# A change to a kernel

A Trainium2 kernel in Tile. Each change is traced through the code before it is run; then its result is given, and at the end why.

## The inputs

From the reference program:

~~~python
D_MODEL = 1024
BATCH = 1
SEQ = 2048
DEPTH = 1
CHUNK = 64
Q_BLOCK = 128
EPS = 1e-6
SB_HEADS = 8
SB_HEAD_DIM = 64
SB_WIDTH = SB_HEADS * SB_HEAD_DIM
MLA_HEADS = 8
MLA_NOPE_DIM = 64
MLA_ROPE_DIM = 32
MLA_V_DIM = 64
MLA_Q_LORA = 384
MLA_KV_LORA = 256
MLA_QK_DIM = MLA_NOPE_DIM + MLA_ROPE_DIM
MLA_WIDTH = MLA_HEADS * MLA_V_DIM
ROPE_THETA = 10000.0
N_BRANCH = 2
IN_SPLIT_SIZES = (SB_WIDTH, SB_WIDTH, SB_WIDTH, SB_WIDTH,
                  MLA_Q_LORA, MLA_KV_LORA, MLA_ROPE_DIM, MLA_WIDTH,
                  N_BRANCH * D_MODEL)
IN_COLS = sum(IN_SPLIT_SIZES)
kernel_name = "hybrid_stickbreaking_mla_gated_block"
_drawn_inputs = setup_inputs
def setup_inputs(seed: int = 0) -> dict:
    key = jax.random.key(seed)
    ks = jax.random.split(key, 16)
    f32 = jnp.float32
    def nrm(k, shape, fan_in):
        return jax.random.normal(k, shape, f32) * (fan_in ** -0.5)
    def gain(k, n):
        return 1.0 + 0.01 * jax.random.normal(k, (DEPTH, n), f32)
    return {
        "x": jax.random.normal(ks[0], (BATCH, SEQ, D_MODEL), f32),
        "norm_in_g": gain(ks[1], D_MODEL),
        "w_in": nrm(ks[2], (DEPTH, D_MODEL, IN_COLS), D_MODEL),
        "b_gate": 0.1 * jax.random.normal(ks[3], (DEPTH, N_BRANCH * D_MODEL), f32),
        "q_norm_g": gain(ks[4], MLA_Q_LORA),
        "w_q_up": nrm(ks[5], (DEPTH, MLA_Q_LORA, MLA_HEADS * MLA_QK_DIM), MLA_Q_LORA),
        "kv_norm_g": gain(ks[6], MLA_KV_LORA),
        "w_kv_up": nrm(ks[7], (DEPTH, MLA_KV_LORA, MLA_HEADS * (MLA_NOPE_DIM + MLA_V_DIM)), MLA_KV_LORA),
        "w_o_sb": nrm(ks[8], (DEPTH, SB_WIDTH, D_MODEL), SB_WIDTH),
        "w_o_mla": nrm(ks[9], (DEPTH, MLA_WIDTH, D_MODEL), MLA_WIDTH),
        "w_out": nrm(ks[10], (DEPTH, D_MODEL, D_MODEL), D_MODEL),
        "norm_f_g": 1.0 + 0.01 * jax.random.normal(ks[11], (D_MODEL,), f32),
    }
def setup_inputs(seed=0):
    import zlib
    import numpy as np
    out = dict(_drawn_inputs(seed))
    spreads = {}
    factors = {'norm_in_g': 8.0, 'b_gate': 7.292, 'q_norm_g': 8.0, 'kv_norm_g': 8.0, 'norm_f_g': 5.653}
    for name, (base, spread) in spreads.items():
        noise = np.random.default_rng([zlib.crc32(name.encode()), seed]).standard_normal(out[name].shape)
        drawn = base * np.exp(spread * noise) if base else spread * noise
        out[name] = __import__('jax').numpy.asarray(drawn.astype(out[name].dtype))
    for name, factor in factors.items():
        out[name] = (out[name] * factor).astype(out[name].dtype)
    return out
~~~

## The kernel

This version passes the check below. Parts that the changes do not touch are left out, as marked.

~~~python
from contextlib import ExitStack
import numpy as np
import concourse.bass as bass
import concourse.tile as tile
from concourse import mybir
F32 = mybir.dt.float32
F16 = mybir.dt.float16
AF = mybir.ActivationFunctionType
ALU = mybir.AluOpType
AX = mybir.AxisListType
P = 128
S = 2048
D = 1024
NB = S // P
KD = D // P
H = 8
WB = 384
EPS = 1e-6
HS = 2.0 ** 10
WS = 2.0 ** 14
PS = 2.0 ** 14
QS = 2.0 ** -20
TINY = 1e-30
NEG = -3.0e38
PLAN = [16] * 8 + [10] * 8
def block_kernel(tc, x, norm_in_g, w_in, w_ck, b_gate, q_norm_g, w_q_up, kv_norm_g, w_kv_up,
                 w_o_sb, w_o_mla, w_out, norm_f_g, rope, out):
    nc = tc.nc
    V, A, G, T, SP = nc.vector, nc.scalar, nc.gpsimd, nc.tensor, nc.sync
    with ExitStack() as ctx:
        const = ctx.enter_context(tc.tile_pool(name="const", bufs=1))
        big = ctx.enter_context(tc.tile_pool(name="big", bufs=1))
        sm = ctx.enter_context(tc.tile_pool(name="sm", bufs=6))
        dram = ctx.enter_context(tc.tile_pool(name="dram", bufs=1, space=bass.MemoryType.DRAM))
        qk_d = [dram.tile([P, NB, 6, 128], F16, name=f"qkd{b}") for b in range(H // 2)]
        v_d = [dram.tile([P, NB, 2, 128], F16, name=f"vd{b}") for b in range(H // 2)]
        mq_d = [dram.tile([P, NB, 4, 3, 128], F16, name=f"mqd{g}") for g in range(2)]
        mk_d = dram.tile([P, NB, H + 1, 128], F16, name="mkd")
        mv_d = dram.tile([P, NB, H, 128], F16, name="mvd")
        o_d = dram.tile([P, NB, 1024], F32, name="od")
        g_d = [dram.tile([P, 3072], F32, name=f"gd{i}") for i in range(NB)]
        g_in = const.tile([P, KD], F32, name="g_in")
        g_q = const.tile([P, 3], F32, name="g_q")
        g_kv = const.tile([P, 2], F32, name="g_kv")
        rp = const.tile([P, NB, 64], F32, name="rp")
        mhalf = const.tile([P, 1], F32, name="mhalf")
        SP.dma_start(out=g_in, in_=norm_in_g)
        SP.dma_start(out=g_q, in_=q_norm_g)
        SP.dma_start(out=g_kv, in_=kv_norm_g)
        SP.dma_start(out=rp, in_=rope)
        V.memset(mhalf, -0.5)
        def abs_of(g, n, name):
            a = const.tile([P, n], F32, name=name)
            V.tensor_scalar(out=a, in0=g, scalar1=-1.0, scalar2=None, op0=ALU.mult)
            V.tensor_tensor(out=a, in0=a, in1=g, op=ALU.max)
            return a
        ag_in = abs_of(g_in, KD, "ag_in")
        ag_q = abs_of(g_q, 3, "ag_q")
        ag_kv = abs_of(g_kv, 2, "ag_kv")
        def inv_rms(ssq, c1, c0, f):
            V.tensor_scalar(out=f, in0=ssq, scalar1=c1, scalar2=c0, op0=ALU.mult, op1=ALU.add)
            G.tensor_tensor(out=f, in0=f, in1=mhalf, op=ALU.pow)
        def scale_from_max(am, m):
            V.tensor_reduce(out=m, in_=am, axis=AX.X, op=ALU.max)
            G.partition_all_reduce(m, m, P, bass.bass_isa.ReduceOp.max)
            V.tensor_scalar(out=m, in0=m, scalar1=TINY, scalar2=None, op0=ALU.max)
        def prep_w(src, kk, n, g, ag, name):
            m = const.tile([P, 1], F32, name=f"m_{name}")
            am = sm.tile([P, KD], F32, name="am", tag="am")
            kh = 4 if kk == 8 else kk
            st = []
            for k0 in range(0, kk, kh):
                s = wst.tile([P, 4 * WB], F32, name="wf", tag="wf")[:, 0:kh * n].rearrange("p (k c) -> p k c", c=n)
                SP.dma_start(out=s, in_=src[:, k0:k0 + kh, :])
                V.tensor_reduce(out=am[:, k0:k0 + kh], in_=s, axis=AX.X, op=ALU.max, apply_absolute_value=True)
                st.append(s)
            V.tensor_tensor(out=am[:, 0:kk], in0=am[:, 0:kk], in1=ag, op=ALU.mult)
            scale_from_max(am[:, 0:kk], m)
            gs = sm.tile([P, KD], F32, name="gs", tag="gs")
            rm = sm.tile([P, 1], F32, name="rm", tag="rm")
            V.reciprocal(out=rm, in_=m)
            V.tensor_scalar(out=gs[:, 0:kk], in0=g, scalar1=rm, scalar2=WS, op0=ALU.mult, op1=ALU.mult)
            hi = wst.tile([P, 8 * WB], F16, name="wh", tag="wh")[:, 0:kk * n].rearrange("p (k c) -> p k c", c=n)
            lo = wst.tile([P, 8 * WB], F16, name="wl", tag="wl")[:, 0:kk * n].rearrange("p (k c) -> p k c", c=n)
            for k in range(kk):
                s = st[k // kh][:, k % kh, :]
                A.activation(out=hi[:, k, :], in_=s, func=AF.Copy, scale=gs[:, k:k + 1])
                V.scalar_tensor_tensor(out=lo[:, k, :], in0=s, scalar=gs[:, k:k + 1], in1=hi[:, k, :],
                                       op0=ALU.mult, op1=ALU.subtract)
            return hi, lo, m
        def split(src, scale, hi, lo):
            A.activation(out=hi, in_=src, func=AF.Copy, scale=scale)
            V.scalar_tensor_tensor(out=lo, in0=src, scalar=scale, in1=hi, op0=ALU.mult, op1=ALU.subtract)
        def gemm(ps, xh, xl, wh, wl, kk, first=True, last=True):
            for k in range(kk):
                T.matmul(out=ps, lhsT=xh(k), rhs=wh(k), start=(k == 0), stop=False)
                T.matmul(out=ps, lhsT=xh(k), rhs=wl(k), start=False, stop=False)
                T.matmul(out=ps, lhsT=xl(k), rhs=wh(k), start=False, stop=(k == kk - 1))
        with ExitStack() as actx:
            wst = actx.enter_context(tc.tile_pool(name="wst", bufs=2))
            psum = actx.enter_context(tc.tile_pool(name="psum", bufs=2, space=bass.MemoryType.PSUM))
            un = actx.enter_context(tc.tile_pool(name="un", bufs=3))
            kvp = actx.enter_context(tc.tile_pool(name="kvp", bufs=3))
            rows = actx.enter_context(tc.tile_pool(name="rows", bufs=2))
            one = actx.enter_context(tc.tile_pool(name="one", bufs=1))
            def ps_mm():
                return psum.tile([P, 512], F32, name="mm", tag="mm")
            def ps_z():
                return psum.tile([P, 1024], F32, name="z", tag="z")
            def ps_av():
                return psum.tile([P, 512], F32, name="av", tag="av")
            hT = big.tile([P, 2 * KD, S], F16, name="hT", tag="big")
            junk = one.tile([P, 384], mybir.dt.bfloat16, name="junk")
            def u_tile():
                return un.tile([P, 1032], F32, name="U", tag="U")
            def b_tile():
                return un.tile([P, 1032], F32, name="B", tag="B")
            def hl_tile(n):
                return un.tile([P, 2048], F16, name="hl", tag="hl", bufs=2)[:, 0:2 * n]
            for i in range(NB):
                xt = b_tile()[:, 0:1024]
                SP.dma_start(out=xt, in_=x[i * P:(i + 1) * P, :])
                hl = hl_tile(1024)
                ssq = sm.tile([P, 1], F32, name="ssq", tag="ssq")
                f = sm.tile([P, 1], F32, name="f", tag="f")
                A.activation(out=u_tile()[:, 0:1024], in_=xt, func=AF.Square, accum_out=ssq)
                inv_rms(ssq, HS ** -2 / D, EPS * HS ** -2, f)
                split(xt, f, hl[:, 0:1024], hl[:, 1024:2048])
                SP.dma_start_transpose(out=hT[:, :, i * P:(i + 1) * P], in_=hl)
            def proj(ps, i, wh, wl):
                gemm(ps, lambda k: hT[:, k, i * P:(i + 1) * P], lambda k: hT[:, KD + k, i * P:(i + 1) * P],
                     lambda k: wh[:, k, :], lambda k: wl[:, k, :], KD)
            def sb_prep(hp):
                wh, wl, m = prep_w(w_in[hp], KD, WB, g_in, ag_in, f"sb{hp}")
                zc = const.tile([P, 1], F32, name=f"zc{hp}")
                nzc = const.tile([P, 1], F32, name=f"nzc{hp}")
                of = const.tile([P, 1], F32, name=f"of{hp}")
                V.tensor_scalar(out=zc, in0=m, scalar1=m, scalar2=2.0 ** -11, op0=ALU.mult, op1=ALU.mult)
                V.tensor_scalar(out=nzc, in0=zc, scalar1=-1.0, scalar2=None, op0=ALU.mult)
                V.tensor_scalar(out=of, in0=m, scalar1=2.0 ** -4 / PS, scalar2=None, op0=ALU.mult)
                return wh, wl, zc, nzc, of
            def sb_project(hp, pre):
                wh, wl = pre[0:2]
                for i in range(NB):
                    ps = ps_mm()[:, 0:WB]
                    proj(ps, i, wh, wl)
                    r = rows.tile([P, 1536], F16, name="r", tag="r", bufs=3)
# ... lines 148 to 151 left out
                    rt = rows.tile([P, 12, 128], F16, name="rt", tag="rt", bufs=3)
                    SP.dma_start_transpose(out=rt[:, 0:6, :], in_=r[:, 256:1024])
                    SP.dma_start(out=qk_d[hp][:, i], in_=rt[:, 0:6, :])
                    SP.dma_start(out=v_d[hp][:, i].rearrange("p b e -> p (b e)"), in_=r[:, 0:256])
                    yield
            def av_chunk(av, hl, vt, blk0, n, first, last):
                nb = n // P
                t = un.tile([P, 16, 128], F16, name="hlT", tag="hlT", bufs=2)
                SP.dma_start_transpose(out=t[:, 0:2 * nb, :], in_=hl)
                for j in range(nb):
                    T.matmul(out=av[:, 0:128], lhsT=t[:, j, :], rhs=vt[blk0 // 8][:, blk0 % 8 + j, :],
                             start=(first and j == 0), stop=False)
                    T.matmul(out=av[:, 0:64], lhsT=t[:, nb + j, :], rhs=vt[blk0 // 8][:, blk0 % 8 + j, 0:64],
                             start=False, stop=(last and j == nb - 1))
            def o_group(col):
                cur = {}
                def put(av, f, i):
                    if i % 4 == 0:
                        cur["t"] = kvp.tile([P, 4, 64], F32, name="ot", tag="ot", bufs=2)
                    o = cur["t"][:, i % 4, :]
                    A.activation(out=o, in_=av[:, 64:128], func=AF.Copy, scale=f)
                    V.scalar_tensor_tensor(out=o, in0=av[:, 0:64], scalar=f, in1=o, op0=ALU.mult, op1=ALU.add)
                    if i % 4 == 3:
                        SP.dma_start(out=o_d[:, i - 3:i + 1, col:col + 64], in_=cur["t"])
                return put
            def kv_tiles(ks, vs):
                kt, vt = [], []
                for src, dst, nm in ((ks, kt, "kt"), (vs, vt, "vt")):
                    for a in range(2):
                        t = kvp.tile([P, 8, 128], F16, name=nm, tag=nm, bufs=3)
                        SP.dma_start(out=t, in_=src[:, 8 * a:8 * a + 8, :])
                        dst.append(t)
                return kt, vt
            def chunks(i):
                L = S - i * P
                return [(0, L)] if i >= 8 else [(0, L - 1024), (L - 1024, 1024)]
            def scores(z, kt, stats, b0, n, extra=None):
                subs = [(s, min(512, n - s)) for s in range(0, n, 512)]
                mats = [(st, kt) for st in stats] + ([extra] if extra else [])
                for a, (st, mv) in enumerate(mats):
                    half, o = mv[b0 // 8], b0 % 8
                    for s, c in subs:
                        T.matmul(out=z[:, s:s + c], lhsT=st,
                                 rhs=half[:, o + s // P:o + (s + c) // P, :].rearrange("p a b -> p (a b)"),
                                 start=(a == 0), stop=(a == len(mats) - 1))
            def sb_units(h, pre):
# ... lines 198 to 200 left out
                for i in range(NB):
                    if i % 4 == 0:
                        qt4 = kvp.tile([P, 4, 3, 128], F16, name="qt", tag="qt", bufs=2)
# ... lines 204 to 209 left out
                    for ci, (c0, n) in enumerate(cks):
                        z = ps_z()
                        scores(z, kt, [qt[:, 0:128], qt[:, 128:256]], i + c0 // P, n)
                        U, B = u_tile(), b_tile()
# ... lines 214 to 234 left out
            def normed_ct(i, wh, wl, n, nk, m24, m14, cdim):
                ps = ps_mm()[:, 0:n]
                proj(ps, i, wh, wl)
                ssq = sm.tile([P, 1], F32, name="ssq", tag="ssq")
                f = sm.tile([P, 1], F32, name="f", tag="f")
                A.activation(out=junk[:, 0:cdim], in_=ps[:, 0:cdim], func=AF.Square, scale=m24, accum_out=ssq)
                inv_rms(ssq, 1.0 / cdim, EPS, f)
                V.tensor_tensor(out=f, in0=f, in1=m14, op=ALU.mult)
                c = rows.tile([P, 768], F16, name="c", tag="c")
                split(ps[:, 0:cdim], f, c[:, 0:cdim], c[:, cdim:2 * cdim])
                ct = rows.tile([P, 6, 128], F16, name="ct", tag="ct")
                SP.dma_start_transpose(out=ct[:, 0:2 * nk, :], in_=c[:, 0:2 * cdim])
                return ps, ct
            def scaled(m, e, name):
                t = const.tile([P, 1], F32, name=name)
                V.tensor_scalar(out=t, in0=m, scalar1=e, scalar2=None, op0=ALU.mult)
                return t
            def rotate(ps3, i, res):
                a = ps3.shape[1]
                t = sm.tile([P, 4, 32], F32, name="rt1", tag="rt1", bufs=2)[:, 0:a, :]
                c = rp[:, i, 0:32].unsqueeze(1).broadcast_to([P, a, 32])
                s0 = rp[:, i, 32:48].unsqueeze(1).broadcast_to([P, a, 16])
                s1 = rp[:, i, 48:64].unsqueeze(1).broadcast_to([P, a, 16])
                V.tensor_tensor(out=res, in0=ps3, in1=c, op=ALU.mult)
                V.tensor_tensor(out=t[:, :, 0:16], in0=ps3[:, :, 16:32], in1=s0, op=ALU.mult)
                V.tensor_tensor(out=t[:, :, 16:32], in0=ps3[:, :, 0:16], in1=s1, op=ALU.mult)
                V.tensor_tensor(out=res, in0=res, in1=t, op=ALU.add)
            def prep_up(w, kk, n, g, ag, name):
                wv = w.rearrange("(k p) e -> p k e", p=P)
                m = const.tile([P, 1], F32, name=f"m_{name}")
                am = sm.tile([P, KD], F32, name="am", tag="am")
                hn = n // 2
                st = []
                for c in range(2):
                    s = wst.tile([P, 4 * WB], F32, name="wf", tag="wf")[:, 0:kk * hn].rearrange("p (k c) -> p k c", c=hn)
                    SP.dma_start(out=s, in_=wv[:, :, c * hn:(c + 1) * hn])
                    V.tensor_reduce(out=am[:, c * kk:(c + 1) * kk], in_=s, axis=AX.X, op=ALU.max,
                                    apply_absolute_value=True)
                    V.tensor_tensor(out=am[:, c * kk:(c + 1) * kk], in0=am[:, c * kk:(c + 1) * kk], in1=ag, op=ALU.mult)
                    st.append(s)
                scale_from_max(am[:, 0:2 * kk], m)
                gs = sm.tile([P, KD], F32, name="gs", tag="gs")
                rm = sm.tile([P, 1], F32, name="rm", tag="rm")
                V.reciprocal(out=rm, in_=m)
                V.tensor_scalar(out=gs[:, 0:kk], in0=g, scalar1=rm, scalar2=WS, op0=ALU.mult, op1=ALU.mult)
                hi = wst.tile([P, 8 * WB], F16, name="wh", tag="wh")[:, 0:kk * n].rearrange("p (k c) -> p k c", c=n)
                lo = wst.tile([P, 8 * WB], F16, name="wl", tag="wl")[:, 0:kk * n].rearrange("p (k c) -> p k c", c=n)
                for c in range(2):
                    for k in range(kk):
                        split(st[c][:, k, :], gs[:, k:k + 1], hi[:, k, c * hn:(c + 1) * hn], lo[:, k, c * hn:(c + 1) * hn])
                return hi, lo, m
            def up(ct, nk, uh, ul, hn):
                z = ps_z()
                for c in range(2):
                    gemm(z[:, c * 512:c * 512 + hn], lambda k: ct[:, k, :], lambda k: ct[:, nk + k, :],
                         lambda k: uh[:, k, c * hn:(c + 1) * hn], lambda k: ul[:, k, c * hn:(c + 1) * hn], nk)
                return z
            def mq_prep():
                wh, wl, mcq = prep_w(w_in[4], KD, 384, g_in, ag_in, "cq")
                uh, ul, mq = prep_up(w_q_up, 3, 768, g_q, ag_q, "qu")
                m24, m14 = scaled(mcq, 2.0 ** -24, "cq24"), scaled(mcq, 2.0 ** -14, "cq14")
                return wh, wl, uh, ul, mq, m24, m14
            def mq_project(pre):
                wh, wl, uh, ul, mq, m24, m14 = pre
                for i in range(NB):
                    _, ct = normed_ct(i, wh, wl, 384, 3, m24, m14, 384)
                    z = up(ct, 3, uh, ul, 384)
                    for g in range(2):
                        zg = z[:, g * 512:g * 512 + 384].rearrange("p (h c) -> p h c", h=4)
                        r = rows.tile([P, 1536], F16, name="r", tag="r", bufs=3)
                        rv = r.rearrange("p (h c) -> p h c", h=4)
                        split(zg[:, :, 0:64], QS, rv[:, :, 0:64], rv[:, :, 64:128])
                        V.tensor_copy(out=rv[:, :, 128:256].rearrange("p h (l c) -> p h l c", l=2),
                                      in_=rv[:, :, 0:128].rearrange("p h (l c) -> p h l c", l=2)[:, :, ::-1, :])
                        rr = sm.tile([P, 4, 32], F32, name="rr", tag="rr", bufs=2)
                        rotate(zg[:, :, 64:96], i, rr)
                        rb = rr.unsqueeze(2).broadcast_to([P, 4, 2, 32])
                        rh = rv[:, :, 256:320].rearrange("p h (l c) -> p h l c", l=2)
                        rl = rv[:, :, 320:384].rearrange("p h (l c) -> p h l c", l=2)
                        A.copy(out=rh, in_=rb)
                        V.tensor_tensor(out=rl, in0=rb, in1=rh, op=ALU.subtract)
                        rt = rows.tile([P, 12, 128], F16, name="rt", tag="rt", bufs=3)
                        SP.dma_start_transpose(out=rt, in_=r)
                        SP.dma_start(out=mq_d[g][:, i].rearrange("p h a c -> p (h a) c"), in_=rt)
                    yield
            def mk_prep(mq):
                wh, wl, mck = prep_w(w_ck, KD, 288, g_in, ag_in, "ck")
                uh, ul, mkv = prep_up(w_kv_up, 2, 1024, g_kv, ag_kv, "kvu")
                m24, m14 = scaled(mck, 2.0 ** -24, "ck24"), scaled(mck, 2.0 ** -14, "ck14")
                mk = const.tile([P, 1], F32, name="mk")
                rmk = const.tile([P, 1], F32, name="rmk")
                fkn = const.tile([P, 1], F32, name="fkn")
                fkr = const.tile([P, 1], F32, name="fkr")
                V.tensor_tensor(out=mk, in0=mck, in1=mkv, op=ALU.max)
                V.reciprocal(out=rmk, in_=mk)
                V.tensor_scalar(out=fkn, in0=mkv, scalar1=rmk, scalar2=QS, op0=ALU.mult, op1=ALU.mult)
                V.tensor_scalar(out=fkr, in0=mck, scalar1=rmk, scalar2=None, op0=ALU.mult)
                mzc = const.tile([P, 1], F32, name="mzc")
                V.tensor_scalar(out=mzc, in0=mk, scalar1=mq, scalar2=float(2.0 ** -8 / np.sqrt(96.0)),
                                op0=ALU.mult, op1=ALU.mult)
                mof = scaled(mkv, 2.0 ** -4 / PS, "mof")
                return wh, wl, uh, ul, m24, m14, fkn, fkr, mzc, mof
            def mk_project(pre):
                wh, wl, uh, ul, m24, m14, fkn, fkr = pre[0:8]
                for i in range(NB):
                    ps, ct = normed_ct(i, wh, wl, 288, 2, m24, m14, 256)
                    r = rows.tile([P, 1536], F16, name="r", tag="r", bufs=3)
                    rr = sm.tile([P, 4, 32], F32, name="rr", tag="rr", bufs=2)
# ... lines 343 to 352 left out
                    rvt = rows.tile([P, 1536], F16, name="r", tag="r", bufs=3)[:, 0:1024].rearrange("p (h l c) -> p h l c", h=8, l=2)
                    split(zv[:, :, 1, :], QS, rvt[:, :, 0, :], rvt[:, :, 1, :])
                    rt = rows.tile([P, 12, 128], F16, name="rt", tag="rt", bufs=3)
# ... lines 356 to 359 left out
            m3 = one.tile([P, NB, 128], F16, name="m3")
            def mla_units(h, pre):
                mzc, mof = pre[8:10]
                if h == 0:
                    SP.dma_start(out=m3, in_=mk_d[:, :, 8, :])
                kt, vt = kv_tiles(mk_d[:, :, h, :], mv_d[:, :, h, :])
                put = o_group(512 + h * 64)
                for i in range(NB):
                    if i % 4 == 0:
                        qt4 = kvp.tile([P, 4, 3, 128], F16, name="qt", tag="qt", bufs=2)
                        SP.dma_start(out=qt4.rearrange("p i a c -> p i (a c)"),
                                     in_=mq_d[h // 4][:, i:i + 4, h % 4].rearrange("p i a c -> p i (a c)"))
                    qt = qt4[:, i % 4].rearrange("p a c -> p (a c)")
                    av = ps_av()
                    cks = chunks(i)
                    mx = sm.tile([P, 4], F32, name="mx", tag="mx")
                    ls = sm.tile([P, 2], F32, name="ls", tag="ls")
                    G.memset(mx, NEG)
                    zs = []
                    for ci, (c0, n) in enumerate(cks):
                        z = ps_z()
                        scores(z, kt, [qt[:, 0:128], qt[:, 128:256]], i + c0 // P, n, (qt[:, 256:384], [m3[:, 0:8, :], m3[:, 8:16, :]]))
                        Z = u_tile() if ci == 0 else b_tile()
                        lo_c = 64 if ci == 0 else 0
                        if ci == 0:
                            G.memset(Z[64:128, 0:64], NEG)
                            V.tensor_scalar(out=Z[0:64, 0:64], in0=z[0:64, 0:64], scalar1=mzc[0:64], scalar2=None,
                                            op0=ALU.mult, op1=ALU.max, accum_out=mx[0:64, 2:3])
                        V.tensor_scalar(out=Z[:, lo_c:n], in0=z[:, lo_c:n], scalar1=mzc, scalar2=None,
                                        op0=ALU.mult, op1=ALU.max, accum_out=mx[:, ci:ci + 1])
                        zs.append(Z)
                    nb = sm.tile([P, 1], F32, name="nb", tag="nb")
                    V.tensor_reduce(out=nb, in_=mx, axis=AX.X, op=ALU.max, negate=True)
                    for ci, (c0, n) in enumerate(cks):
                        Z = zs[ci]
                        A.activation(out=Z[:, 0:n], in_=Z[:, 0:n], func=AF.Exp, bias=nb, accum_out=ls[:, ci:ci + 1])
                        hl = hl_tile(n)
                        hi, lo = hl[:, 0:n], hl[:, n:2 * n]
                        A.activation(out=hi, in_=Z[:, 0:n], func=AF.Copy, scale=PS)
                        V.scalar_tensor_tensor(out=lo, in0=Z[:, 0:n], scalar=PS, in1=hi,
                                               op0=ALU.mult, op1=ALU.subtract)
                        av_chunk(av, hl, vt, i + c0 // P, n, ci == 0, ci == len(cks) - 1)
                    f = sm.tile([P, 1], F32, name="fo", tag="fo")
                    if len(cks) == 2:
                        V.tensor_tensor(out=ls[:, 0:1], in0=ls[:, 0:1], in1=ls[:, 1:2], op=ALU.add)
                    V.reciprocal(out=f, in_=ls[:, 0:1])
                    V.tensor_tensor(out=f, in0=f, in1=mof, op=ALU.mult)
                    put(av, f, i)
                    yield
            def gate_prep(b):
                c0 = b * WB
                wh, wl, m = prep_w(w_in[5 + b], KD, WB, g_in, ag_in, f"gt{b}")
                mf = scaled(m, 2.0 ** -24, f"gt24{b}")
                bc = max(0, 1024 - c0)
                bt = None
                if bc < WB:
                    bt = wst.tile([P, WB], F32, name="bt", tag="bt")
                    SP.dma_start(out=bt[:, bc:WB], in_=b_gate[0:1, c0 + bc - 1024:c0 + WB - 1024].broadcast_to([P, WB - bc]))
                return wh, wl, mf, bc, bt, c0
            def gate_project(pre):
                wh, wl, mf, bc, bt, c0 = pre
                for i in range(NB):
                    ps = ps_mm()[:, 0:WB]
                    proj(ps, i, wh, wl)
                    go = rows.tile([P, WB], F32, name="go", tag="go")
                    if bc > 0:
                        A.activation(out=go[:, 0:min(bc, WB)], in_=ps[:, 0:min(bc, WB)], func=AF.Copy, scale=mf)
                    if bc < WB:
                        V.scalar_tensor_tensor(out=go[:, bc:WB], in0=ps[:, bc:WB], scalar=mf, in1=bt[:, bc:WB],
                                               op0=ALU.mult, op1=ALU.add)
                    SP.dma_start(out=g_d[i][:, c0:c0 + WB], in_=go)
                    yield
            pre = {}
            def dense(kind, b=0):
                def prepare():
                    if kind == "sb":
                        pre[kind, b] = sb_prep(b)
                    elif kind == "mq":
                        pre[kind, b] = mq_prep()
                    elif kind == "mk":
                        pre[kind, b] = mk_prep(pre["mq", 0][4])
                    else:
                        pre[kind, b] = gate_prep(b)
                def project():
                    f = {"sb": lambda p: sb_project(b, p), "mq": mq_project, "mk": mk_project, "g": gate_project}[kind]
                    return f(pre[kind, b])
                return prepare, project
            blocks = [dense("sb", b) for b in range(4)] + [dense("mq"), dense("mk")] + [dense("g", b) for b in range(8)]
            def dense_stream():
                blocks[0][0]()
                for j, (_, project) in enumerate(blocks):
                    for i, _ in enumerate(project()):
                        if i == 2 and j + 1 < len(blocks):
                            blocks[j + 1][0]()
                        yield
            ds = dense_stream()
            def advance(n):
                for _ in range(n):
                    next(ds, None)
            advance(NB)
            plan = PLAN
# ... lines 461 to 470 left out
            def tail_scale(ws, name):
                m = const.tile([P, 1], F32, name=f"m_{name}")
                am = const.tile([P, 8], F32, name=f"am_{name}")
                V.memset(am, 0.0)
                j = 0
                for w in ws:
                    wv = w.rearrange("(k p) e -> p k e", p=P)
                    for k in range(wv.shape[1]):
                        s = wst.tile([P, 4 * WB], F32, name="wf", tag="wf")[:, 0:1024]
                        SP.dma_start(out=s, in_=wv[:, k, :])
                        V.tensor_reduce(out=am[:, j:j + 1], in_=s, axis=AX.X, op=ALU.max, apply_absolute_value=True)
                        j += 1
                scale_from_max(am, m)
                r = const.tile([P, 1], F32, name=f"r_{name}")
                V.reciprocal(out=r, in_=m)
                V.tensor_scalar(out=r, in0=r, scalar1=WS, scalar2=None, op0=ALU.mult)
                return m, r
            m_o, r_o = tail_scale([w_o_sb, w_o_mla], "wo")
            m_w, r_w = tail_scale([w_out], "wout")
            mow = const.tile([P, 1], F32, name="mow")
            V.tensor_scalar(out=mow, in0=m_o, scalar1=m_w, scalar2=2.0 ** -56, op0=ALU.mult, op1=ALU.mult)
            WHL = big.tile([P, 32, 1024], F16, name="WHL", tag="big")
            WH, WL = WHL[:, 0:16, :], WHL[:, 16:32, :]
            k0 = 0
            for w, r in ((w_o_sb, r_o), (w_o_mla, r_o), (w_out, r_w)):
                wv = w.rearrange("(k p) e -> p k e", p=P)
                for k in range(wv.shape[1]):
                    s = wst.tile([P, 4 * WB], F32, name="wf", tag="wf")[:, 0:1024]
                    SP.dma_start(out=s, in_=wv[:, k, :])
                    split(s, r, WH[:, k0, :], WL[:, k0, :])
                    k0 += 1
        with tc.tile_pool(name="tl", bufs=3, reuse_waits="tile") as tp, \
                tc.tile_pool(name="tps", bufs=8, space=bass.MemoryType.PSUM, reuse_waits="tile") as tps:
            gf = tp.tile([P, D], F32, name="gf", bufs=1)
            junk = tp.tile([P, D], mybir.dt.bfloat16, name="junk2", bufs=1)
            SP.dma_start(out=gf, in_=norm_f_g.broadcast_to([P, D]))
            def token_split(u, name):
                am = sm.tile([P, 1], F32, name=f"am{name}", tag=f"am{name}")
                r = sm.tile([P, 1], F32, name=f"r{name}", tag=f"r{name}")
                V.tensor_reduce(out=am, in_=u, axis=AX.X, op=ALU.max, apply_absolute_value=True)
                V.tensor_scalar(out=am, in0=am, scalar1=TINY, scalar2=None, op0=ALU.max)
                V.reciprocal(out=r, in_=am)
                V.tensor_scalar(out=r, in0=r, scalar1=PS, scalar2=None, op0=ALU.mult)
                hl = tp.tile([P, 2048], F16, name=f"hl{name}", bufs=2)
                split(u, r, hl[:, 0:1024], hl[:, 1024:2048])
                ut = tp.tile([P, 16, 128], F16, name=f"ut{name}", bufs=2)
                SP.dma_start_transpose(out=ut, in_=hl)
                return ut, am
            for i in range(NB):
                gt = tp.tile([P, 3072], F32, name="gt")
                ot = tp.tile([P, 1024], F32, name="ot2")
                xt = tp.tile([P, 1024], F32, name="xt", bufs=4)
                SP.dma_start(out=gt, in_=g_d[i])
                SP.dma_start(out=ot, in_=o_d[:, i, :])
                SP.dma_start(out=xt, in_=x[i * P:(i + 1) * P, :])
                V.tensor_tensor(out=ot, in0=ot, in1=gt[:, 0:1024], op=ALU.mult)
                A.activation(out=gt, in_=gt, func=AF.Sigmoid)
                V.tensor_tensor(out=ot, in0=ot, in1=gt[:, 0:1024], op=ALU.mult)
                ut, am1 = token_split(ot, "a")
                for br in range(2):
                    for n in range(2):
                        z = tps.tile([P, 512], F32, name="y", bufs=6)
# ... lines 533 to 540 left out
                f = sm.tile([P, 1], F32, name="fy", tag="fy")
                V.tensor_scalar(out=f, in0=am2, scalar1=am1, scalar2=mow, op0=ALU.mult, op1=ALU.mult)
                xo = xt
                for n in range(2):
                    ps = tps.tile([P, 512], F32, name="yo", bufs=2)
                    gemm(ps, lambda k: mt[:, k, :], lambda k: mt[:, 8 + k, :],
                         lambda k: WH[:, 8 + k, n * 512:(n + 1) * 512],
                         lambda k: WL[:, 8 + k, n * 512:(n + 1) * 512], 8)
                    V.scalar_tensor_tensor(out=xo[:, n * 512:(n + 1) * 512], in0=ps, scalar=f,
                                           in1=xt[:, n * 512:(n + 1) * 512], op0=ALU.mult, op1=ALU.add)
                ssq = sm.tile([P, 1], F32, name="ssq", tag="ssq")
                fi = sm.tile([P, 1], F32, name="f", tag="f")
                A.activation(out=junk, in_=xo, func=AF.Square, accum_out=ssq)
                inv_rms(ssq, 1.0 / D, EPS, fi)
                V.scalar_tensor_tensor(out=xo, in0=xo, scalar=fi, in1=gf, op0=ALU.mult, op1=ALU.mult)
                SP.dma_start(out=out[i * P:(i + 1) * P, :], in_=xo)
def _rope_rows():
    half = 16
    inv = (np.float32(10000.0) ** (-np.arange(half, dtype=np.float32) / np.float32(half))).astype(np.float32)
    ang = np.arange(S, dtype=np.float32)[:, None] * inv[None, :]
    c, s = np.cos(ang), np.sin(ang)
    t = np.concatenate([c, c, -s, s], axis=1).astype(np.float32) * np.float32(QS)
    return np.ascontiguousarray(t[::-1].reshape(NB, P, 64).transpose(1, 0, 2))
def kernel(x, norm_in_g, w_in, b_gate, q_norm_g, w_q_up, kv_norm_g, w_kv_up,
# ... lines 565 to 567 left out
    def cols(g):
        return np.ascontiguousarray(np.asarray(g).reshape(-1, P).T)
    def rowblock(a):
        return a.reshape(KD, P, -1).transpose(1, 0, 2)
# ... lines 572 to 594 left out
    for name, a in ins:
        a = np.ascontiguousarray(a)
        arrays[f"in_{name}_dram"] = a
        args.append(nc.dram_tensor(f"in_{name}_dram", a.shape, mybir.dt.from_np(a.dtype), kind="ExternalInput").ap())
    args.append(nc.dram_tensor("out_0_dram", (S, D), F32, kind="ExternalOutput").ap())
# ... lines 600 to 605 left out
~~~

## The check

Each version is built for the chip and then run in the instruction-level simulator with its race detector on. The run must end, and the outputs must be finite and agree with the reference within bounds. A version can fail by a data race, a semaphore race, a deadlock, NaN or inf, wrong values, a read of memory that it has not written, or a refusal by the build. The simulator fills memory that was never written with NaN and refuses most reads of bytes that still belong to an earlier tile. Tile gives a tile its slot at its first write; tiles of one tag take their slots in the order in which the code first writes them, while other ready work may be reordered; a deadlock over slots is found when the kernel is built.

## Change 1, to the kernel above

~~~diff
--- before.py
+++ after.py
@@ -49,22 +49,28 @@
         SP.dma_start(out=g_kv, in_=kv_norm_g)
         SP.dma_start(out=rp, in_=rope)
         V.memset(mhalf, -0.5)
-        def abs_of(g, n, name):
-            a = const.tile([P, n], F32, name=name)
-            V.tensor_scalar(out=a, in0=g, scalar1=-1.0, scalar2=None, op0=ALU.mult)
-            V.tensor_tensor(out=a, in0=a, in1=g, op=ALU.max)
+        def largest_square(g, n, name):
+            a = const.tile([P, 1], F32, name=name)
+            t = const.tile([P, n], F32, name=name + "t")
+            V.tensor_tensor(out=t, in0=g, in1=g, op=ALU.mult)
+            V.tensor_reduce(out=a, in_=t, axis=AX.X, op=ALU.max)
             return a
-        ag_in = abs_of(g_in, KD, "ag_in")
-        ag_q = abs_of(g_q, 3, "ag_q")
-        ag_kv = abs_of(g_kv, 2, "ag_kv")
+        g2_in = largest_square(g_in, KD, "g2_in")
+        g2_q = largest_square(g_q, 3, "g2_q")
+        g2_kv = largest_square(g_kv, 2, "g2_kv")
+        wjunk = const.tile([P, 4 * WB], mybir.dt.bfloat16, name="wjunk")
         def inv_rms(ssq, c1, c0, f):
             V.tensor_scalar(out=f, in0=ssq, scalar1=c1, scalar2=c0, op0=ALU.mult, op1=ALU.add)
             G.tensor_tensor(out=f, in0=f, in1=mhalf, op=ALU.pow)
-        def scale_from_max(am, m):
-            V.tensor_reduce(out=m, in_=am, axis=AX.X, op=ALU.max)
+        def bound_of(ss, g2, m, rm):
+            V.tensor_reduce(out=m, in_=ss, axis=AX.X, op=ALU.add)
+            if g2 is not None:
+                V.tensor_tensor(out=m, in0=m, in1=g2, op=ALU.mult)
             G.partition_all_reduce(m, m, P, bass.bass_isa.ReduceOp.max)
             V.tensor_scalar(out=m, in0=m, scalar1=TINY, scalar2=None, op0=ALU.max)
-        def prep_w(src, kk, n, g, ag, name):
+            G.tensor_tensor(out=rm, in0=m, in1=mhalf, op=ALU.pow)
+            V.tensor_tensor(out=m, in0=m, in1=rm, op=ALU.mult)
+        def prep_w(src, kk, n, g, g2, name):
             m = const.tile([P, 1], F32, name=f"m_{name}")
             am = sm.tile([P, KD], F32, name="am", tag="am")
             kh = 4 if kk == 8 else kk
@@ -72,13 +78,12 @@
             for k0 in range(0, kk, kh):
                 s = wst.tile([P, 4 * WB], F32, name="wf", tag="wf")[:, 0:kh * n].rearrange("p (k c) -> p k c", c=n)
                 SP.dma_start(out=s, in_=src[:, k0:k0 + kh, :])
-                V.tensor_reduce(out=am[:, k0:k0 + kh], in_=s, axis=AX.X, op=ALU.max, apply_absolute_value=True)
+                A.activation(out=wjunk[:, 0:kh * n], in_=s.rearrange("p k c -> p (k c)"), func=AF.Square,
+                             accum_out=am[:, len(st):len(st) + 1])
                 st.append(s)
-            V.tensor_tensor(out=am[:, 0:kk], in0=am[:, 0:kk], in1=ag, op=ALU.mult)
-            scale_from_max(am[:, 0:kk], m)
             gs = sm.tile([P, KD], F32, name="gs", tag="gs")
             rm = sm.tile([P, 1], F32, name="rm", tag="rm")
-            V.reciprocal(out=rm, in_=m)
+            bound_of(am[:, 0:len(st)], g2, m, rm)
             V.tensor_scalar(out=gs[:, 0:kk], in0=g, scalar1=rm, scalar2=WS, op0=ALU.mult, op1=ALU.mult)
             hi = wst.tile([P, 8 * WB], F16, name="wh", tag="wh")[:, 0:kk * n].rearrange("p (k c) -> p k c", c=n)
             lo = wst.tile([P, 8 * WB], F16, name="wl", tag="wl")[:, 0:kk * n].rearrange("p (k c) -> p k c", c=n)
@@ -101,8 +106,11 @@
             psum = actx.enter_context(tc.tile_pool(name="psum", bufs=2, space=bass.MemoryType.PSUM))
             un = actx.enter_context(tc.tile_pool(name="un", bufs=3))
             kvp = actx.enter_context(tc.tile_pool(name="kvp", bufs=3))
-            rows = actx.enter_context(tc.tile_pool(name="rows", bufs=2))
             one = actx.enter_context(tc.tile_pool(name="one", bufs=1))
+            rctx = actx.enter_context(ExitStack())
+            rows = rctx.enter_context(tc.tile_pool(name="rows", bufs=2))
+            more = []
+            count = [0]
             def ps_mm():
                 return psum.tile([P, 512], F32, name="mm", tag="mm")
             def ps_z():
@@ -110,20 +118,24 @@
             def ps_av():
                 return psum.tile([P, 512], F32, name="av", tag="av")
             hT = big.tile([P, 2 * KD, S], F16, name="hT", tag="big")
-            junk = one.tile([P, 384], mybir.dt.bfloat16, name="junk")
             def u_tile():
                 return un.tile([P, 1032], F32, name="U", tag="U")
             def b_tile():
                 return un.tile([P, 1032], F32, name="B", tag="B")
             def hl_tile(n):
-                return un.tile([P, 2048], F16, name="hl", tag="hl", bufs=2)[:, 0:2 * n]
+                count[0] += 1
+                pool, bufs = (more[0], 3) if more and count[0] % 5 % 2 == 0 else (un, 2)
+                return pool.tile([P, 2048], F16, name="hl", tag="hl", bufs=bufs)[:, 0:2 * n]
+            def hlT_tile():
+                pool, bufs = (more[0], 3) if more and count[0] % 5 % 2 == 0 else (un, 2)
+                return pool.tile([P, 16, 128], F16, name="hlT", tag="hlT", bufs=bufs)
             for i in range(NB):
-                xt = b_tile()[:, 0:1024]
+                xt = (b_tile() if i % 2 else u_tile())[:, 0:1024]
                 SP.dma_start(out=xt, in_=x[i * P:(i + 1) * P, :])
-                hl = hl_tile(1024)
+                hl = (hlT_tile().rearrange("p a c -> p (a c)") if i % 2 else hl_tile(1024))
                 ssq = sm.tile([P, 1], F32, name="ssq", tag="ssq")
                 f = sm.tile([P, 1], F32, name="f", tag="f")
-                A.activation(out=u_tile()[:, 0:1024], in_=xt, func=AF.Square, accum_out=ssq)
+                A.activation(out=hl[:, 0:1024], in_=xt, func=AF.Square, accum_out=ssq)
                 inv_rms(ssq, HS ** -2 / D, EPS * HS ** -2, f)
                 split(xt, f, hl[:, 0:1024], hl[:, 1024:2048])
                 SP.dma_start_transpose(out=hT[:, :, i * P:(i + 1) * P], in_=hl)
@@ -131,7 +143,7 @@
                 gemm(ps, lambda k: hT[:, k, i * P:(i + 1) * P], lambda k: hT[:, KD + k, i * P:(i + 1) * P],
                      lambda k: wh[:, k, :], lambda k: wl[:, k, :], KD)
             def sb_prep(hp):
-                wh, wl, m = prep_w(w_in[hp], KD, WB, g_in, ag_in, f"sb{hp}")
+                wh, wl, m = prep_w(w_in[hp], KD, WB, g_in, g2_in, f"sb{hp}")
                 zc = const.tile([P, 1], F32, name=f"zc{hp}")
                 nzc = const.tile([P, 1], F32, name=f"nzc{hp}")
                 of = const.tile([P, 1], F32, name=f"of{hp}")
@@ -156,12 +168,14 @@
                     yield
             def av_chunk(av, hl, vt, blk0, n, first, last):
                 nb = n // P
-                t = un.tile([P, 16, 128], F16, name="hlT", tag="hlT", bufs=2)
+                t = hlT_tile()
                 SP.dma_start_transpose(out=t[:, 0:2 * nb, :], in_=hl)
                 for j in range(nb):
-                    T.matmul(out=av[:, 0:128], lhsT=t[:, j, :], rhs=vt[blk0 // 8][:, blk0 % 8 + j, :],
+                    v = vt[blk0 // 8][:, blk0 % 8 + j, :]
+                    T.matmul(out=av[:, 0:64], lhsT=t[:, j, :], rhs=v[:, 0:64],
                              start=(first and j == 0), stop=False)
-                    T.matmul(out=av[:, 0:64], lhsT=t[:, nb + j, :], rhs=vt[blk0 // 8][:, blk0 % 8 + j, 0:64],
+                    T.matmul(out=av[:, 0:64], lhsT=t[:, j, :], rhs=v[:, 64:128], start=False, stop=False)
+                    T.matmul(out=av[:, 0:64], lhsT=t[:, nb + j, :], rhs=v[:, 0:64],
                              start=False, stop=(last and j == nb - 1))
             def o_group(col):
                 cur = {}
@@ -169,8 +183,7 @@
                     if i % 4 == 0:
                         cur["t"] = kvp.tile([P, 4, 64], F32, name="ot", tag="ot", bufs=2)
                     o = cur["t"][:, i % 4, :]
-                    A.activation(out=o, in_=av[:, 64:128], func=AF.Copy, scale=f)
-                    V.scalar_tensor_tensor(out=o, in0=av[:, 0:64], scalar=f, in1=o, op0=ALU.mult, op1=ALU.add)
+                    A.activation(out=o, in_=av[:, 0:64], func=AF.Copy, scale=f)
                     if i % 4 == 3:
                         SP.dma_start(out=o_d[:, i - 3:i + 1, col:col + 64], in_=cur["t"])
                 return put
@@ -237,7 +250,7 @@
                 proj(ps, i, wh, wl)
                 ssq = sm.tile([P, 1], F32, name="ssq", tag="ssq")
                 f = sm.tile([P, 1], F32, name="f", tag="f")
-                A.activation(out=junk[:, 0:cdim], in_=ps[:, 0:cdim], func=AF.Square, scale=m24, accum_out=ssq)
+                A.activation(out=wjunk[:, 0:cdim], in_=ps[:, 0:cdim], func=AF.Square, scale=m24, accum_out=ssq)
                 inv_rms(ssq, 1.0 / cdim, EPS, f)
                 V.tensor_tensor(out=f, in0=f, in1=m14, op=ALU.mult)
                 c = rows.tile([P, 768], F16, name="c", tag="c")
@@ -259,7 +272,7 @@
                 V.tensor_tensor(out=t[:, :, 0:16], in0=ps3[:, :, 16:32], in1=s0, op=ALU.mult)
                 V.tensor_tensor(out=t[:, :, 16:32], in0=ps3[:, :, 0:16], in1=s1, op=ALU.mult)
                 V.tensor_tensor(out=res, in0=res, in1=t, op=ALU.add)
-            def prep_up(w, kk, n, g, ag, name):
+            def prep_up(w, kk, n, g, g2, name):
                 wv = w.rearrange("(k p) e -> p k e", p=P)
                 m = const.tile([P, 1], F32, name=f"m_{name}")
                 am = sm.tile([P, KD], F32, name="am", tag="am")
@@ -268,14 +281,12 @@
                 for c in range(2):
                     s = wst.tile([P, 4 * WB], F32, name="wf", tag="wf")[:, 0:kk * hn].rearrange("p (k c) -> p k c", c=hn)
                     SP.dma_start(out=s, in_=wv[:, :, c * hn:(c + 1) * hn])
-                    V.tensor_reduce(out=am[:, c * kk:(c + 1) * kk], in_=s, axis=AX.X, op=ALU.max,
-                                    apply_absolute_value=True)
-                    V.tensor_tensor(out=am[:, c * kk:(c + 1) * kk], in0=am[:, c * kk:(c + 1) * kk], in1=ag, op=ALU.mult)
+                    A.activation(out=wjunk[:, 0:kk * hn], in_=s.rearrange("p k c -> p (k c)"), func=AF.Square,
+                                 accum_out=am[:, c:c + 1])
                     st.append(s)
-                scale_from_max(am[:, 0:2 * kk], m)
                 gs = sm.tile([P, KD], F32, name="gs", tag="gs")
                 rm = sm.tile([P, 1], F32, name="rm", tag="rm")
-                V.reciprocal(out=rm, in_=m)
+                bound_of(am[:, 0:2], g2, m, rm)
                 V.tensor_scalar(out=gs[:, 0:kk], in0=g, scalar1=rm, scalar2=WS, op0=ALU.mult, op1=ALU.mult)
                 hi = wst.tile([P, 8 * WB], F16, name="wh", tag="wh")[:, 0:kk * n].rearrange("p (k c) -> p k c", c=n)
                 lo = wst.tile([P, 8 * WB], F16, name="wl", tag="wl")[:, 0:kk * n].rearrange("p (k c) -> p k c", c=n)
@@ -290,8 +301,8 @@
                          lambda k: uh[:, k, c * hn:(c + 1) * hn], lambda k: ul[:, k, c * hn:(c + 1) * hn], nk)
                 return z
             def mq_prep():
-                wh, wl, mcq = prep_w(w_in[4], KD, 384, g_in, ag_in, "cq")
-                uh, ul, mq = prep_up(w_q_up, 3, 768, g_q, ag_q, "qu")
+                wh, wl, mcq = prep_w(w_in[4], KD, 384, g_in, g2_in, "cq")
+                uh, ul, mq = prep_up(w_q_up, 3, 768, g_q, g2_q, "qu")
                 m24, m14 = scaled(mcq, 2.0 ** -24, "cq24"), scaled(mcq, 2.0 ** -14, "cq14")
                 return wh, wl, uh, ul, mq, m24, m14
             def mq_project(pre):
@@ -318,8 +329,8 @@
                         SP.dma_start(out=mq_d[g][:, i].rearrange("p h a c -> p (h a) c"), in_=rt)
                     yield
             def mk_prep(mq):
-                wh, wl, mck = prep_w(w_ck, KD, 288, g_in, ag_in, "ck")
-                uh, ul, mkv = prep_up(w_kv_up, 2, 1024, g_kv, ag_kv, "kvu")
+                wh, wl, mck = prep_w(w_ck, KD, 288, g_in, g2_in, "ck")
+                uh, ul, mkv = prep_up(w_kv_up, 2, 1024, g_kv, g2_kv, "kvu")
                 m24, m14 = scaled(mck, 2.0 ** -24, "ck24"), scaled(mck, 2.0 ** -14, "ck14")
                 mk = const.tile([P, 1], F32, name="mk")
                 rmk = const.tile([P, 1], F32, name="rmk")
@@ -359,7 +370,7 @@
                     yield
             m3 = one.tile([P, NB, 128], F16, name="m3")
             def mla_units(h, pre):
-                mzc, mof = pre[8:10]
+                mzc = pre[8]
                 if h == 0:
                     SP.dma_start(out=m3, in_=mk_d[:, :, 8, :])
                 kt, vt = kv_tiles(mk_d[:, :, h, :], mv_d[:, :, h, :])
@@ -403,12 +414,11 @@
                     if len(cks) == 2:
                         V.tensor_tensor(out=ls[:, 0:1], in0=ls[:, 0:1], in1=ls[:, 1:2], op=ALU.add)
                     V.reciprocal(out=f, in_=ls[:, 0:1])
-                    V.tensor_tensor(out=f, in0=f, in1=mof, op=ALU.mult)
                     put(av, f, i)
                     yield
             def gate_prep(b):
                 c0 = b * WB
-                wh, wl, m = prep_w(w_in[5 + b], KD, WB, g_in, ag_in, f"gt{b}")
+                wh, wl, m = prep_w(w_in[5 + b], KD, WB, g_in, g2_in, f"gt{b}")
                 mf = scaled(m, 2.0 ** -24, f"gt24{b}")
                 bc = max(0, 1024 - c0)
                 bt = None
@@ -421,7 +431,7 @@
                 for i in range(NB):
                     ps = ps_mm()[:, 0:WB]
                     proj(ps, i, wh, wl)
-                    go = rows.tile([P, WB], F32, name="go", tag="go")
+                    go = kvp.tile([P, WB], F32, name="go", tag="go", bufs=2)
                     if bc > 0:
                         A.activation(out=go[:, 0:min(bc, WB)], in_=ps[:, 0:min(bc, WB)], func=AF.Copy, scale=mf)
                     if bc < WB:
@@ -452,6 +462,9 @@
                         if i == 2 and j + 1 < len(blocks):
                             blocks[j + 1][0]()
                         yield
+                    if j == 5:
+                        rctx.close()
+                        more.append(actx.enter_context(tc.tile_pool(name="more", bufs=3, reuse_waits="tile")))
             ds = dense_stream()
             def advance(n):
                 for _ in range(n):
@@ -468,6 +481,7 @@
                     advance(want - done)
                     done = want
             advance(10 ** 6)
+            mof = pre["mk", 0][9]
             def tail_scale(ws, name):
                 m = const.tile([P, 1], F32, name=f"m_{name}")
                 am = const.tile([P, 8], F32, name=f"am_{name}")
@@ -478,11 +492,10 @@
                     for k in range(wv.shape[1]):
                         s = wst.tile([P, 4 * WB], F32, name="wf", tag="wf")[:, 0:1024]
                         SP.dma_start(out=s, in_=wv[:, k, :])
-                        V.tensor_reduce(out=am[:, j:j + 1], in_=s, axis=AX.X, op=ALU.max, apply_absolute_value=True)
+                        A.activation(out=wjunk[:, 0:1024], in_=s, func=AF.Square, accum_out=am[:, j:j + 1])
                         j += 1
-                scale_from_max(am, m)
                 r = const.tile([P, 1], F32, name=f"r_{name}")
-                V.reciprocal(out=r, in_=m)
+                bound_of(am, None, m, r)
                 V.tensor_scalar(out=r, in0=r, scalar1=WS, scalar2=None, op0=ALU.mult)
                 return m, r
             m_o, r_o = tail_scale([w_o_sb, w_o_mla], "wo")
@@ -502,7 +515,6 @@
         with tc.tile_pool(name="tl", bufs=3, reuse_waits="tile") as tp, \
                 tc.tile_pool(name="tps", bufs=8, space=bass.MemoryType.PSUM, reuse_waits="tile") as tps:
             gf = tp.tile([P, D], F32, name="gf", bufs=1)
-            junk = tp.tile([P, D], mybir.dt.bfloat16, name="junk2", bufs=1)
             SP.dma_start(out=gf, in_=norm_f_g.broadcast_to([P, D]))
             def token_split(u, name):
                 am = sm.tile([P, 1], F32, name=f"am{name}", tag=f"am{name}")
@@ -523,7 +535,9 @@
                 SP.dma_start(out=gt, in_=g_d[i])
                 SP.dma_start(out=ot, in_=o_d[:, i, :])
                 SP.dma_start(out=xt, in_=x[i * P:(i + 1) * P, :])
-                V.tensor_tensor(out=ot, in0=ot, in1=gt[:, 0:1024], op=ALU.mult)
+                V.tensor_tensor(out=ot[:, 0:512], in0=ot[:, 0:512], in1=gt[:, 0:512], op=ALU.mult)
+                V.scalar_tensor_tensor(out=ot[:, 512:1024], in0=ot[:, 512:1024], scalar=mof, in1=gt[:, 512:1024],
+                                       op0=ALU.mult, op1=ALU.mult)
                 A.activation(out=gt, in_=gt, func=AF.Sigmoid)
                 V.tensor_tensor(out=ot, in0=ot, in1=gt[:, 0:1024], op=ALU.mult)
                 ut, am1 = token_split(ot, "a")
@@ -550,7 +564,7 @@
                                            in1=xt[:, n * 512:(n + 1) * 512], op0=ALU.mult, op1=ALU.add)
                 ssq = sm.tile([P, 1], F32, name="ssq", tag="ssq")
                 fi = sm.tile([P, 1], F32, name="f", tag="f")
-                A.activation(out=junk, in_=xo, func=AF.Square, accum_out=ssq)
+                A.activation(out=wjunk[:, 0:D], in_=xo, func=AF.Square, accum_out=ssq)
                 inv_rms(ssq, 1.0 / D, EPS, fi)
                 V.scalar_tensor_tensor(out=xo, in0=xo, scalar=fi, in1=gf, op0=ALU.mult, op1=ALU.mult)
                 SP.dma_start(out=out[i * P:(i + 1) * P, :], in_=xo)
~~~

### Trace

1. Hunks in order.
- Setup: `largest_square` gives [P,1] `g2_*`; new const tile `wjunk`, bf16 [P,1536], one buffer; `bound_of` replaces `scale_from_max`.
- `prep_w`: ScalarE `Square` into `wjunk` with `accum_out` replaces the V max; `rm` now comes from `pow`.
- Pools: `rows` is entered last under `rctx`; `more` and `count` are new; `junk` goes.
- `hl_tile`, `hlT_tile`: pick `un` or `more`. The x loop alternates U/B and hl/hlT, with the Square junk in `hl`.
- `av_chunk`, `put`: three matmuls into `av[:, 0:64]`; one activation reads it.
- `normed_ct`: its Square writes `wjunk` instead of `junk`.
- `prep_up`: two Squares into `wjunk`.
- `mof` moves from `mla_units` to the tail; `go` moves to `kvp`.
- After block 5: `rctx.close()`, then `more` opens.
- `tail_scale` and the final norm use `wjunk`.

2. Is `bound_of` a true bound? m becomes sum of squares times max g², maximised over partitions; `rm` = m^-0.5 and then `m*rm` = sqrt(m). Since |s·g| ≤ sqrt(Σs²·max g²), hi stays at or below 2^14, inside F16. For w_in, m is about sqrt(3072)·8/32 ≈ 14, so typical hi is a few hundred and lo about 0.1, still normal F16. The scales `zc`, `of`, `mzc` are built from the same m, so they stay consistent. Each `am` column that is read was written by an `accum_out` (two columns for kk=8; 8 in the tail). Values hold.

3. Are the new operands legal? `G.tensor_tensor` with pow takes SBUF [P,1] operands only. `wjunk` widths are 1536, 1152 (ck, and qu 3·384), 1024 (kvu), 384 and 256, all at most 1536. `A.activation` reads PSUM `av[:, 0:64]` and writes SBUF. No GpSimd operand is in PSUM.

4. Does `av` accumulate correctly? The first matmul, with j=0 and first, has `start=True` over columns 0:64. The next two have `start=False` on the same columns, so they add, as the Trainium skill states in its PSUM page for a set has_written bit. A middle j adds three more terms, and the last one stops. The sum hi·v_hi + hi·v_lo + lo·v_hi equals the old pair of halves added in `put`. This closes.

5. Does the `mof` move keep the scale? `pre[8]` is mzc and `pre["mk", 0][9]` is mof. MLA columns are `512 + h * 64`, so 512:1024, exactly the slice that is multiplied in the tail by `scalar=mof`. The const pool outlives `actx`.

6. Pools. `rows` holds r 9216, rt 9216, c 3072 and ct 3072, which is 24576 bytes. `more` holds 3·4096 twice, also 24576. `rows` is last on the stack at the close, and `gate_project` now takes `go` from `kvp`, so the printed later blocks do not touch `rows`. The printed peak is const 9184, big 65536, sm 4736, wst 39936, un 41152, kvp 23552, one 4096 and rows 24576, taking 32-byte padding: 212768 against about 208 KiB. Lines of `sb_units` are left out, so the total cannot be finished from the print; space stays open.

7. `wjunk` is the one single-buffered tile shared by two streams of work. Who writes it, in code order, around the MLA blocks? `dense_stream` emits the next block's prepare after the third yield (`i == 2`). For j=4 (mq) the order is therefore:
- `normed_ct` for i = 0, 1, 2, each with a Square into `wjunk`;
- `mk_prep`: two Squares for ck, then two for kvu, into `wjunk`;
- `normed_ct` for i = 3 to 15, each with a Square into `wjunk`.
Tile tracks write-after-write on a tile, so the Square of iteration 3 must follow the kvu Squares, which are earlier writes of the same bytes. Can the kvu Squares run before iteration 3?

8. Slots of `wst`, two per tag. `wh` tiles come in code order sb0, sb1, sb2, sb3, cq, qu, ck, kvu. While mq_project runs, cq and qu hold both `wh` slots (and both `wl` slots): `proj(ps, i, wh, wl)` reads cq and `up(ct, 3, uh, ul, 384)` reads qu up to i=15. So ck's `hi` cannot be first written until cq is released, after iteration 15's matmuls.

`wf`: ck has kk=8 and kh=4, so its two `s` tiles take both `wf` slots. They can load early, once qu's split has released them, and the ck Squares and `bound_of` can run early as well. But those tiles are read again by `A.activation(out=hi[:, k, :], in_=s, ...)` and by the `scalar_tensor_tensor` into `lo`. Those write ck's `wh` and `wl`, which wait for cq. Both `wf` slots thus stay held.

kvu's first `s` in `prep_up` is the third `wf` tile of `mk_prep`. Its DMA is its first write and needs ck's first `wf` slot. So the kvu load, and the kvu Square that reads it, come after ck's split.

9. Close the chain:
- Square of `normed_ct(3)` into `wjunk` waits for the kvu Squares (write after write);
- the kvu Squares wait for the kvu load, which waits for a `wf` slot;
- that slot waits for ck's split;
- ck's split waits for cq's `wh` slot;
- that slot waits for mq's `proj` at i=15.
Could `proj` at i=15 run without the Square of iteration 3? Its `ps_mm()` tile needs one of two "mm" slots. The tile of iteration 3 is read by that Square and by a split whose f depends on its `ssq`, so its slot is not released. Iterations 3 and 4 fill both slots, and iteration 5 onward cannot start. The chain is a cycle.

10. Does reordering escape it? The slots are handed out in the code's order of first writes, and the data order on `wjunk` is fixed by the code, so no schedule breaks a link. In the earlier code `junk` was written by `normed_ct` alone, and the weight maxima went through `V.tensor_reduce` into `am`, which rotates over six buffers. The kvu work could then simply wait until mq_project ended; the link through `wjunk` is new.

11. Do the other prepares lock too? The qu Squares come during sb3. cq's split needs sb2's slot, already free, so qu's `wf` loads go through; the printed sb lines write no `wjunk`. gt0 prepares during mk_project: its `wf` slots come free from kvu's split before mk_project begins, so its Squares run early. Only `mk_prep` inside mq_project closes the loop.

12. Left out partly: kernel, mk_project, sb_project, sb_units, the loop over heads and the tail's loop. The cycle rests on printed lines only.

13. Weighing: values, PSUM flags, the `mof` move and the `rows`/`more` exchange hold on the printed lines. Space is tight and not settled. The cycle through `wjunk`, `wf`, `wh` and "mm" arises on every schedule. The forecast is a deadlock, to be found by the build's slot allocation.

Verdict before the run: it deadlocks (chance of passing: 5 in 100).

### Result

The version deadlocked.

~~~text
DeadlockException: Deadlock detected!
Tile bt_14472 (needed by I-14473, InstDMACopy from kernel.py::427) is waiting for a slot of tag 'bt' (without tag= or offset=, a tile's tag is its name) of pool 'wst' (bufs=2); all of that tag's slots are held by bt_11546, bt_12960.
Tile mx_14763 (needed by I-14765, InstMemset from kernel.py::388) is waiting for a slot of tag 'mx' (without tag= or offset=, a tile's tag is its name) of pool 'sm' (bufs=6); all of that tag's slots are held by mx_14090, mx_14209, mx_14324, mx_14475, mx_14587, mx_14691.
Tile wf_5909 (needed by I-5910, InstDMACopy from kernel.py::283) is waiting for a slot of tag 'wf' (without tag= or offset=, a tile's tag is its name) of pool 'wst' (bufs=2); all of that tag's slots are held by wf_5874, wf_5877.
Tile qt_7075 (needed by I-7076, InstDMACopy from kernel.py::217) is waiting for a slot of tag 'qt' (without tag= or offset=, a tile's tag is its name) of pool 'kvp' (bufs=2); all of that tag's slots are held by qt_5440, qt_6367.
Tile kt_7796 (needed by I-7797, InstDMACopy from kernel.py::195) is waiting for a slot of tag 'kt' (without tag= or offset=, a tile's tag is its name) of pool 'kvp' (bufs=3); all of that tag's slots are held by kt_5432, kt_5434, kt_7794.
Tile vt_7800 (needed by I-7801, InstDMACopy from kernel.py::195) is waiting for a slot of tag 'vt' (without tag= or offset=, a tile's tag is its name) of pool 'kvp' (bufs=3); all of that tag's slots are held by vt_5436, vt_5438, vt_7798.
Tile mm_6282 (needed by I-6283, InstMatmult from kernel.py::101) is waiting for a slot of tag 'mm' (without tag= or offset=, a tile's tag is its name) of pool 'psum' (bufs=2); all of that tag's slots are held by mm_6032, mm_6117.
Tile wh_5889 (needed by I-5891, InstActivation from kernel.py::92) is waiting for a slot of tag 'wh' (without tag= or offset=, a tile's tag is its name) of pool 'wst' (bufs=2); all of that tag's slots are held by wh_4211, wh_4246.
[cut]
~~~

## Trying a fix

Steps 7 to 9 found it: `wf_5909` is kvu's load, `wf_5874` and `wf_5877` ck's, `wh_5889` ck's `hi`, `mm_6282` a blocked projection. The message is cut. `normed_ct` needs scratch outside `wjunk`; its own `c` takes no new space, unlike restoring `junk`.

~~~diff
--- before.py
+++ after.py
@@ -251,8 +251,8 @@
                 ssq = sm.tile([P, 1], F32, name="ssq", tag="ssq")
                 f = sm.tile([P, 1], F32, name="f", tag="f")
-                A.activation(out=wjunk[:, 0:cdim], in_=ps[:, 0:cdim], func=AF.Square, scale=m24, accum_out=ssq)
+                c = rows.tile([P, 768], F16, name="c", tag="c")
+                A.activation(out=c[:, 0:cdim], in_=ps[:, 0:cdim], func=AF.Square, scale=m24, accum_out=ssq)
                 inv_rms(ssq, 1.0 / cdim, EPS, f)
                 V.tensor_tensor(out=f, in0=f, in1=m14, op=ALU.mult)
-                c = rows.tile([P, 768], F16, name="c", tag="c")
                 split(ps[:, 0:cdim], f, c[:, 0:cdim], c[:, cdim:2 * cdim])
                 ct = rows.tile([P, 6, 128], F16, name="ct", tag="ct")
~~~

The Square no longer follows kvu's Squares, so `mq_project` can end and release cq's `wh`. `split` overwrites the scratch in `c` after `ssq` is used. Gains near 8 give squares near 64, and even values of 40 give 1600, inside F16. No tile is added, so the printed total stays 212768 bytes against about 208 KiB. Left-out lines or a fault in the `rows`/`more` exchange could still fail it; neither seems likely. Chance of passing: 86 in 100.

The patched version passed the check.

The run bears out that `normed_ct`'s link to `wjunk` closed the cycle, and that space and the `rows`/`more` exchange pass the check; the patched version was not run on a chip. The patch cures the fault and keeps the change. Its Square now waits for a `c` slot, so it must follow the transpose of two trips back, which reads that slot. A separate `junk` of 768 bytes would instead take step 6's printed total to 213536 bytes, above the roughly 208 KiB there.

## Why change 1 failed

The rule that decides is that two writes of the same bytes stay in code order, since Tile tracks write-after-write, while the check states that tiles of one tag are first written in code order. Before the change `junk` was written by `normed_ct` alone and the weight maxima went into `am`, with six buffers, so a stalled preparation held nothing that `mq_project` needed.

On a chip. The build stops while the instructions are being ordered, so no program exists and nothing reaches a chip.

The trace in hindsight. Steps 7 to 9 decided it and hold. Step 6 left space open because lines of `sb_units` are left out; the patched version adds no tile and passes, so the pools fit. The `bt`, `mx`, `qt`, `kt` and `vt` lines of the message are likely later waits behind the same cycle, for the patched version builds with their buffer counts unchanged.

To carry over. When a scratch tile with one buffer becomes shared between a prefetching preparation and the loop it is issued inside, follow its write-after-write order together with the slots that the preparation must wait for until that loop ends.
